# A change to a kernel

A Trainium2 kernel in Tile. Each change is traced through the code before it is run; then its result is given, and at the end why.

## The inputs

From the reference program:

~~~python
D_MODEL = 1024
BATCH = 1
SEQ = 256
DEPTH = 2
HEAD_DIM = 64
A_HEADS = 6
B_HEADS = 5
C_HEADS = 5
MIX_WIDTH = (A_HEADS + B_HEADS + C_HEADS) * HEAD_DIM
DILATED_PATTERNS = ((128, 1), (512, 4), (2048, 16))
MLA_Q_RANK = 256
MLA_KV_RANK = 128
MLA_NOPE_DIM = 64
MLA_ROPE_DIM = 32
MLA_V_DIM = HEAD_DIM
IDX_HEADS = 8
IDX_DIM = 64
IDX_ROPE_DIM = 32
TOPK_MAX = 256
D_FF = 2816
MACARON_WEIGHT = 0.5
N_BUCKETS = 32
MAX_DISTANCE = 128
ROPE_THETA = 10000.0
QBLOCK = 128
RMS_EPS = 1e-6
N_MOD = 9
NEG_INF = -1e30
IN_SPLITS = (A_HEADS * HEAD_DIM, A_HEADS * HEAD_DIM, A_HEADS * HEAD_DIM,
             MLA_Q_RANK, MLA_KV_RANK, MLA_ROPE_DIM,
             C_HEADS * HEAD_DIM, C_HEADS * HEAD_DIM, C_HEADS * HEAD_DIM,
             IDX_HEADS * IDX_DIM, IDX_DIM, IDX_HEADS)
IN_WIDTH = sum(IN_SPLITS)
kernel_name = 'hybrid_dilated_mla_dsa_macaron_adaln'
~~~

The reference program's inputs, by name, type and shape:

~~~text
x: float32 [1, 256, 1024]
c: float32 [1, 1024]
positions: int32 [1, 256]
rel_bias: float32 [32, 11]
ada_w: float32 [2, 1024, 9216]
ada_b: float32 [2, 9216]
norm_ffn1: float32 [2, 1024]
ffn1_w_gu: float32 [2, 1024, 5632]
ffn1_w_down: float32 [2, 2816, 1024]
norm_mix: float32 [2, 1024]
w_in: float32 [2, 1024, 3112]
mla_q_norm: float32 [2, 256]
mla_w_uq: float32 [2, 256, 480]
mla_kv_norm: float32 [2, 128]
mla_w_ukv: float32 [2, 128, 640]
idx_k_norm: float32 [2, 64]
w_out: float32 [2, 1024, 1024]
norm_ffn2: float32 [2, 1024]
ffn2_w_gu: float32 [2, 1024, 5632]
ffn2_w_down: float32 [2, 2816, 1024]
final_norm: float32 [1024]
~~~

## The kernel

This version passes the check below. Parts that the changes do not touch are left out, as marked.

~~~python
from contextlib import ExitStack
import numpy as np
import concourse.bass as bass
import concourse.tile as tile
from concourse import mybir
from concourse._compat import with_exitstack
from concourse.masks import make_identity
F32 = mybir.dt.float32
F32R = mybir.dt.float32r
I32 = mybir.dt.int32
AF = mybir.ActivationFunctionType
ALU = mybir.AluOpType
PSUM = bass.MemoryType.PSUM
DRAM = bass.MemoryType.DRAM
P = 128
DEPTH = 2
D = 1024
KD = D // P
T = 256
NT = T // P
DFF = 2816
NB = DFF // 256
HD = 64
AH, BH, CH = 6, 5, 5
EPS = 1e-6
HP = 400
NEG = -1e30
TOPK = T // 4
IDXH = 8
QA, KA, VA, CQ, CKV, KR, QC, KC, VC, IQ, IK, IW = (
    0, 384, 768, 1152, 1408, 1536, 1568, 1888, 2208, 2528, 3040, 3104)
IN_W = 3112
G1W = 488
SH1, SC1, G1, SH2, SC2, G2, SH3, SC3, G3 = range(9)
MOD_COLS = (SH1, SC1, SH2, SC2, SH3, SC3)
NCOLS = 8 + DEPTH * 24 + DEPTH * len(MOD_COLS) * KD
ROPE_INV = [1.0, 0.5623413324356079, 0.3162277638912201, 0.17782793939113617,
# ... lines 38 to 40 left out
BUCKET_FIRST = [0, 1, 2, 3, 4, 5, 6, 7, 8, 9, 10, 11, 12, 13, 14, 15,
                16, 19, 21, 24, 27, 31, 35, 40, 46, 52, 59, 67, 77, 87, 99, 113]
def ada_unit(l, v, i):
    return ("kc", "ada_w", l, (2 * i, 2 * i + 2), [(v * D, D)])
def gu_unit(name, l, b, side):
    if b == 0:
        return ("kc", name, l, (4 * side, 4 * side + 4), [(0, 256), (DFF, 256)])
    return ("ck", name, l, (0, KD), [(side * DFF + b * 256, 256)])
def dn_unit(name, l, b):
    return ("kc", name, l, (2 * b, 2 * b + 2), [(0, D)])
def win_unit(l, kind, ks, segs):
    return (kind, "w_in", l, ks, segs)
def wo_unit(l, c0, c1):
    return ("rows", "w_out", l, (c0, c1), [(0, D)])
def up_unit(l, part):
    return ("up", part, l, None, None)
def unit_len(u):
    kind, name, l, ks, segs = u
    if kind == "up":
        return 2 * 480 if name == "uq" else 640
    if kind == "rows":
        return 2 * D
    return (ks[1] - ks[0]) * sum(n for _, n in segs)
def unit_data(u, inp):
# ... lines 65 to 67 left out
    if kind == "up":
        return inp["mla_w_ukv"][l].reshape(P, BH, 2, HD).transpose(0, 2, 1, 3).reshape(P, -1)
    w = inp[name][l]
    if kind == "rows":
# ... lines 72 to 78 left out
def g1_units(l):
    segs = [(CQ, 384), (IK, 64), (KR, 32), (IW, 8)]
    return [win_unit(l, "kc", (0, 4), segs), win_unit(l, "kc", (4, 8), segs)]
def g2_units(l):
    return [win_unit(l, "kc", (0, 4), [(IQ, 512)]), win_unit(l, "kc", (4, 8), [(IQ, 512)])]
def c_units(l):
    return [win_unit(l, "ck", (0, 8), [(QC, 256)]), win_unit(l, "ck", (0, 8), [(QC + 256, 256)]),
            win_unit(l, "ck", (0, 8), [(QC + 512, 256)]), win_unit(l, "kc", (0, 8), [(VC + 128, 192)])]
def a_units(l):
    return [win_unit(l, "ck", (0, 8), [(QA + P * j, P), (KA + P * j, P)]) for j in range(3)]
def av_units(l):
    return [win_unit(l, "kc", (0, 4), [(VA, 384)]), win_unit(l, "kc", (4, 8), [(VA, 384)])]
WO_ORDER = [(3, 4), (5, 6), (7, 0), (1, 2)]
class Stream:
    def __init__(self):
        self.units = []
    def add(self, u):
        self.units.append(u)
def spread(n, parts, i):
    return n * (i + 1) // parts - n * i // parts
@with_exitstack
def trunk(ctx, tc, stream, x, cols, rows, positions, rel_bias, ada_b, final_norm, onehot, addc, inv, out, order):
    nc = tc.nc
    V, S, G, PE, SY = nc.vector, nc.scalar, nc.gpsimd, nc.tensor, nc.sync
    cst = ctx.enter_context(tc.tile_pool(name="cst", bufs=1))
    wk = ctx.enter_context(tc.tile_pool(name="wk", bufs=2))
    ps = ctx.enter_context(tc.tile_pool(name="ps", bufs=4, space=PSUM))
    dr = ctx.enter_context(tc.tile_pool(name="dr", bufs=1, space=DRAM))
    off = [0]
    cnt = [0]
    def nm(s):
        cnt[0] += 1
        return f"{s}_{cnt[0]}"
    def load(u, tag="raw"):
        n = unit_len(u)
        if tag == "raw":
            t = wk.tile([P, 2048], F32, tag="raw", name=nm("raw"), bufs=3)
        else:
            t = x4(nm("up"))
        SY.dma_start(t[:, :n], stream[off[0]:off[0] + P * n].rearrange("(p n) -> p n", p=P))
        off[0] += P * n
        order.append(u)
        return t
    def x4(name, dt=F32):
        return wk.tile([P, D], dt, tag="x4", name=name, bufs=9)
    def split(src, big=False):
        n = src.shape[1]
        if big:
            hi, lo = x4(nm("xhi"), F32R), x4(nm("xlo"), F32R)
        else:
            hi = wk.tile([P, 1024], F32R, tag="hi", name=nm("hi"), bufs=6)
            lo = wk.tile([P, 1024], F32R, tag="lo", name=nm("lo"), bufs=6)
        S.copy(hi[:, :n], src)
        V.tensor_sub(lo[:, :n], src, hi[:, :n].bitcast(F32))
        return hi, lo
    def split_unit(t, n, big=False):
        h = n // 2
        return [split(t[:, 0:h], big), split(t[:, h:n], big)]
    def psB():
        return ps.tile([P, 512], F32, tag="B", name=nm("pb"))
    def psA():
        return ps.tile([P, 512], F32, tag="A", name=nm("pa"))
    def mm3(o, a, b, asl, bsl, first, last):
        ah, al = a
        bh, bl = b
        PE.matmul(o, ah[asl], bh[bsl], start=first, stop=False)
        PE.matmul(o, ah[asl], bl[bsl], start=False, stop=False)
        PE.matmul(o, al[asl], bh[bsl], start=False, stop=last)
    h = []
    for t in range(NT):
        ht = cst.tile([P, D], F32, name=f"h{t}")
        h.append(ht)
    colt = cst.tile([P, NCOLS], F32, name="colt")
    SY.dma_start(colt, cols)
    pos_i = cst.tile([P, NT], I32, name="pos_i")
    SY.dma_start(pos_i, positions)
    invt = cst.tile([P, 16], F32, name="invt")
    SY.dma_start(invt, bass.AP(tensor=inv.tensor, offset=inv.offset, ap=[[0, P], [1, 16]]))
    ident = cst.tile([P, P], F32, name="ident")
    make_identity(nc, ident)
    identr = cst.tile([P, P], F32R, name="identr")
    V.tensor_copy(identr, ident)
    ones_f = wk.tile([P, T], F32, tag="sil", name="ones_f")[:, 0:P]
    V.memset(ones_f, 1.0)
    ones_c = cst.tile([P, 1], F32, name="ones_c")
    V.memset(ones_c, 1.0)
    ones_r = cst.tile([P, P], F32R, name="ones_r")
    V.tensor_copy(ones_r, ones_f)
    mhalf = cst.tile([P, 4], F32, name="mhalf")
    V.memset(mhalf, -0.5)
    invn = cst.tile([P, 3], F32, name="invn")
    for i, w in enumerate((256, 128, 64)):
        V.memset(invn[:, i:i + 1], 1.0 / w)
    cond = cst.tile([P, KD], F32, name="cond")
    S.activation(cond, colt[:, 0:8], AF.Silu)
    def rsqrt(dst, src):
        G.tensor_tensor(dst, src, mhalf[:, :src.shape[1]], op=ALU.pow)
    cosf = cst.tile([P, NT, 32], F32, name="cosf")
    sinf = cst.tile([P, NT, 32], F32, name="sinf")
    def rope_tables():
        pos = cst.tile([P, NT], F32, name="pos")
        V.tensor_copy(pos, pos_i)
        a = cst.tile([P, NT, 16], F32, name="rt_a")
        k = cst.tile([P, NT, 16], F32, name="rt_k")
        kh = cst.tile([P, NT, 16], F32, name="rt_kh")
        kl = cst.tile([P, NT, 16], F32, name="rt_kl")
        for t in range(NT):
            V.tensor_scalar(a[:, t], invt, pos[:, t:t + 1], None, op0=ALU.mult)
        magic = 1.5 * 2.0 ** 23
        two_pi = 2.0 * np.pi
        def bits(v, n):
            e = np.floor(np.log2(abs(v)))
            q = 2.0 ** (e - n + 1)
            return float(np.round(v / q) * q)
# ... lines 193 to 196 left out
        V.tensor_scalar(k, k, magic, None, op0=ALU.add)
        V.tensor_scalar(k, k, -magic, None, op0=ALU.add)
        V.tensor_scalar(kh, k, 1.0 / 4096.0, None, op0=ALU.mult)
        V.tensor_scalar(kh, kh, magic, None, op0=ALU.add)
        V.tensor_scalar(kh, kh, -magic, None, op0=ALU.add)
        V.tensor_scalar(kh, kh, 4096.0, None, op0=ALU.mult)
# ... lines 203 to 208 left out
        V.tensor_tensor(kl, a, k, op=ALU.max)
# ... lines 210 to 214 left out
    nbias = AH + CH + 1
    biasm = cst.tile([P, nbias, T], F32, name="biasm")
    def bias_tables():
        rb = cst.tile([32, nbias], F32, name="rb")
        V.memset(rb, 0.0)
        G.dma_start(rb[:, 0:AH + CH], rel_bias)
        oh = wk.tile([P, D], F32, tag="tok", name="oh")
# ... lines 222 to 225 left out
        g = wk.tile([P, D], F32, tag="tok", name="gtab")
        G.dma_start(g[0:nbias, 512:1024], addc)
        V.tensor_add(g[0:nbias, 0:512], p[0:nbias, :], g[0:nbias, 512:1024])
        scr = dr.tile([nbias, 512], F32, name="scr")
        G.dma_start(scr, g[0:nbias, 0:512])
        flip = wk.tile([P, T], F32, tag="sil", name="flip")[:, 0:P]
        G.memset(flip, 0.0)
        G.affine_select(out=flip, in_=flip, compare_op=ALU.not_equal, fill=1.0, base=-(P - 1),
                        pattern=[[1, P]], channel_multiplier=1)
        src = scr[:, :]
        for q in range(nbias // 4):
            s = wk.tile([P, D], F32, tag="tok", name=nm("brev"))
# ... lines 238 to 243 left out
    class Ada:
        def __init__(self, l, v):
            self.l, self.v, self.i = l, v, 0
            self.acc = None
# ... lines 248 to 266 left out
        def finish(self):
            l, v, acc = self.l, self.v, self.acc
            if v in (G1, G2, G3):
                hi, lo = split(acc)
                g = wk.tile([P, D], F32, tag="gate", name=nm("gate"), bufs=1)
# ... lines 272 to 282 left out
            m = wk.tile([P, KD], F32, tag="modc", name=nm("modc"), bufs=8)
# ... lines 284 to 292 left out
    class Jobs:
        def __init__(self, jobs, parts):
            self.q = [Ada(*j) for j in jobs]
            self.n = 4 * len(jobs)
            self.parts, self.i = parts, 0
        def run(self):
            for _ in range(spread(self.n, self.parts, self.i)):
                self.q[0].step()
                if self.q[0].i == 4:
                    self.q.pop(0)
            self.i += 1
    def rstd_of(t, z):
        ss = wk.tile([P, 4], F32, tag="ss", name=nm("ss"), bufs=4)
        for j in range(2):
            js = slice(j * 512, (j + 1) * 512)
            S.activation(z[:, js], h[t][:, js], AF.Square, scale=1.0 / 32.0, accum_out=ss[:, j:j + 1])
        V.scalar_tensor_tensor(ss[:, 2:3], ss[:, 0:1], EPS, ss[:, 1:2], op0=ALU.add, op1=ALU.add)
        rsqrt(ss[:, 3:4], ss[:, 2:3])
        return ss[:, 3:4]
    def norm_a(t, bank=None):
        z = wk.tile([P, D], F32, tag="tok", name=nm("z"))
# ... lines 314 to 326 left out
    def norm_b(t, nT, z, pp, a, sh):
        for j in range(2):
            for c in range(4):
                k = 4 * j + c
                o = z[:, k * P:(k + 1) * P]
                if j == 0:
                    V.tensor_scalar(o, pp[j][:, c * P:(c + 1) * P], a[:, k:k + 1], sh[:, k:k + 1],
                                    op0=ALU.mult, op1=ALU.add)
                else:
                    S.activation(o, pp[j][:, c * P:(c + 1) * P], AF.Identity, bias=sh[:, k:k + 1], scale=a[:, k:k + 1])
            zz = z[:, j * 512:(j + 1) * 512].rearrange("p (c t) -> p c t", c=4)
            hs = nT[0][:, 4 * j:4 * j + 4, t * P:(t + 1) * P]
            S.copy(hs, zz)
            V.tensor_sub(nT[1][:, 4 * j:4 * j + 4, t * P:(t + 1) * P], zz, hs.bitcast(F32))
    def norm(l, vsc, vsh, early=None):
        nT = [wk.tile([P, KD, T], F32R, tag=f"nT{i}", name=nm("nT"), bufs=1) for i in range(2)]
        def one(t):
            with tc.high_priority(offset=HP):
                z, pp = norm_a(t) if early is None else early[t]
                norm_b(t, nT, z, pp, mods[l, vsc], mods[l, vsh])
        return nT, [lambda t=t: one(t) for t in range(NT)]
    def residual(t, j, acc, g):
        z = wk.tile([P, T * 2], F32, tag="rz", name=nm("rz"))
        js = slice(j * 512, (j + 1) * 512)
        with tc.high_priority(offset=HP):
            V.tensor_tensor(z, acc[t][j], g[:, js], op=ALU.mult)
            V.tensor_add(h[t][:, js], h[t][:, js], z)
    def rowacc(acc, t, js_, a, w, first, last):
        ts_ = slice(t * P, (t + 1) * P)
        for x, y in ((0, 0), (0, 1), (1, 0)):
            for j in js_:
                PE.matmul(acc[t][j], a[x][:, ts_], w[y][:, j * 512:(j + 1) * 512],
                          start=first and x + y == 0, stop=last and x == 1)
    def chunk_tile():
        return (wk.tile([P, T], F32R, tag="chh", name=nm("chh"), bufs=6),
                wk.tile([P, T], F32R, tag="chl", name=nm("chl"), bufs=6))
    def ffn(l, wgu, wdn, nT, norm_fns, jobs, gate_v, first=False):
        acc = [[None, None], [None, None]]
        skew = 2
        gu_units_, dn_units_, act = {}, {}, {}
        def get_gu(b):
            if b not in gu_units_:
                gg = split_unit(load(gu_unit(wgu, l, b, 0)), 2048)
                uu = split_unit(load(gu_unit(wgu, l, b, 1)), 2048)
                gu_units_[b] = (gg, uu)
            return gu_units_[b]
        def gu_mm(p, f):
            gg, uu = get_gu(f // 2)
            for w, o in ((gg[f % 2], 0), (uu[f % 2], 256)):
                for k in range(KD):
                    mm3(p[:, o:o + T], w, (nT[0][:, k], nT[1][:, k]), (slice(None), slice(k * P, (k + 1) * P)),
                        slice(None), k == 0, k == KD - 1)
        def gu_rows(t):
            p = psB()
            ws = [w for side in get_gu(0) for w in side]
            for k in range(KD):
                a = [n[:, k, t * P:(t + 1) * P] for n in nT]
                cs = slice((k % 2) * 512, (k % 2 + 1) * 512)
                mm3(p, a, ws[k // 2], slice(None), (slice(None), cs), k == 0, k == KD - 1)
            sil = wk.tile([P, T], F32, tag="sil", name=nm("sil"))
            S.activation(sil, p[:, 0:256], AF.Silu)
            pr = wk.tile([P, T], F32, tag="pr", name=nm("pr"))
            V.tensor_tensor(pr, sil, p[:, 256:512], op=ALU.mult)
            return pr
        def gu_act(p, f):
            sil = wk.tile([P, T], F32, tag="sil", name=nm("sil"))
            S.activation(sil, p[:, 0:256], AF.Silu)
            pr = wk.tile([P, T], F32, tag="pr", name=nm("pr"))
            V.tensor_tensor(pr, sil, p[:, 256:512], op=ALU.mult)
            ch = chunk_tile()
            S.copy(ch[0], pr)
            V.tensor_sub(ch[1], pr, ch[0].bitcast(F32))
            act[f] = ch
        def down(f, t, js_):
            rowacc(acc, t, js_, act[f], dn_units_[f // 2][f % 2], f == 0, f == 2 * NB - 1)
        for t in range(NT):
            norm_fns[t]()
        pr = [gu_rows(t) for t in range(NT)]
        for f in range(2):
            p = psB()
            for t in range(NT):
                PE.transpose(p[:, t * P:(t + 1) * P], pr[t][:, f * P:(f + 1) * P], ident)
            act[f] = chunk_tile()
            S.copy(act[f][0], p[:, 0:T])
            V.tensor_sub(act[f][1], p[:, 0:T], act[f][0].bitcast(F32))
        for b in range(NB):
            get_gu(b)
            for f in (2 * b, 2 * b + 1):
                if b:
                    p = psB()
                    gu_mm(p, f)
                    with tc.high_priority(offset=HP):
                        gu_act(p, f)
            dn_units_[b] = split_unit(load(dn_unit(wdn, l, b)), 2048, b >= NB - skew)
            jobs.run()
            if b == 6 and first:
                bias_tables()
                rope_tables()
            if b == 1:
                for t in range(NT):
                    for j in range(2):
                        acc[t][j] = psA()
            for bd in ([NB - skew - 1] if b == NB - 1 else [b - 1] if 1 <= b < NB - skew else []):
                for f in (2 * bd, 2 * bd + 1):
                    for t in range(NT):
                        down(f, t, range(2))
        for t in range(NT):
            for j in range(2):
                for f in range(2 * (NB - skew), 2 * NB):
                    down(f, t, [j])
                residual(t, j, acc, mods[l, gate_v])
    def rope_inplace(xv, t, g):
        ta = wk.tile([P, T], F32, tag="sil", name=nm("ta"))
        tb = wk.tile([P, T], F32, tag="pr", name=nm("tb"))
        t1 = ta[:, 0:32 * g].rearrange("p (g d) -> p g d", g=g)
        t2 = tb[:, 0:32 * g].rearrange("p (g d) -> p g d", g=g)
        V.tensor_tensor(t1, xv, cosf[:, t, None, :].to_broadcast([P, g, 32]), op=ALU.mult)
        V.tensor_tensor(t2[:, :, 0:16], xv[:, :, 16:32], sinf[:, t, None, 0:16].to_broadcast([P, g, 16]), op=ALU.mult)
        V.tensor_tensor(t2[:, :, 16:32], xv[:, :, 0:16], sinf[:, t, None, 16:32].to_broadcast([P, g, 16]), op=ALU.mult)
        V.tensor_add(xv, t1, t2)
    def mixer(l, nT, norm_fns, jobs):
        sl = slice(None)
        gains = wk.tile([P, 448], F32, tag="gains", name=nm("gains"), bufs=1)
        SY.dma_start(gains, bass.AP(tensor=rows.tensor, offset=rows.offset + l * 448, ap=[[0, P], [1, 448]]))
        def tok_proj(p, t, ws, w0, width):
            k = 0
            nk = sum(n for _, n in ws)
            for w, n in ws:
                for i in range(n):
                    a = (nT[0][:, k, t * P:(t + 1) * P], nT[1][:, k, t * P:(t + 1) * P])
                    wv = w0(i)
                    PE.matmul(p, a[0], w[0][:, wv], start=(k == 0), stop=False)
                    PE.matmul(p, a[0], w[1][:, wv], start=False, stop=False)
                    PE.matmul(p, a[1], w[0][:, wv], start=False, stop=(k == nk - 1))
                    k += 1
        def kc_split(units):
            ws = []
            for u in units:
                n = unit_len(u)
                nk = u[3][1] - u[3][0]
                for w in split_unit(load(u), n):
                    ws.append((w, nk // 2))
            return ws, n // nk
        def tok_full(t, units_ws, width):
            p = psA()
            tok_proj(p[:, 0:width], t, units_ws, lambda i: slice(i * width, (i + 1) * width), width)
            return p
        norm_fns[0]()
        w1, wd1 = kc_split(g1_units(l))
        kn, iw = [], []
        ikr, cqk = [], []
        norm_fns[1]()
        for t in range(NT):
            p = tok_full(t, w1, wd1)
            st = wk.tile([P, 12], F32, tag="st", name=nm("st"), bufs=2)
            cc = wk.tile([P, 488], F32, tag="cc", name=nm("cc"), bufs=2)
            for i, (a, b) in enumerate(((0, 256), (256, 384), (384, 448))):
                S.activation(cc[:, a:b], p[:, a:b], AF.Square, accum_out=st[:, i:i + 1])
            V.tensor_tensor(st[:, 3:6], st[:, 0:3], invn, op=ALU.mult)
            V.tensor_scalar(st[:, 6:9], st[:, 3:6], EPS, None, op0=ALU.add)
            rsqrt(st[:, 9:12], st[:, 6:9])
            for i, (a, b) in enumerate(((0, 256), (256, 384), (384, 448))):
                V.scalar_tensor_tensor(cc[:, a:b], p[:, a:b], st[:, 9 + i:10 + i], gains[:, a:b],
                                       op0=ALU.mult, op1=ALU.mult)
            S.copy(cc[:, 448:480], p[:, 448:480])
            S.activation(cc[:, 480:488], p[:, 480:488], AF.Copy, scale=float(IDXH ** -0.5 * HD ** -0.5))
            rope_inplace(bass.AP(tensor=cc.tensor, offset=cc[:, 384:385].offset, ap=[cc[:, 384:385].ap[0], [64, 2], [1, 32]]), t, 2)
            cqk.append(cc)
            rep = wk.tile([P, T], F32, tag="sil", name=nm("rep"))[:, 0:P].rearrange("p (a b) -> p a b", a=2)
            V.tensor_copy(rep, cc[:, None, 384:448].to_broadcast([P, 2, HD]))
            ikr.append(rep)
        w2, wd2 = kc_split(g2_units(l))
        tok = []
        for t in range(NT):
            tk = wk.tile([P, D], F32, tag="tok", name=nm("iqq"))
            p = tok_full(t, w2, wd2)
            S.copy(tk[:, 0:512], p)
            rope_inplace(tk[:, 0:512].rearrange("p (g d) -> p g d", g=8)[:, :, 0:32], t, 8)
            tok.append(tk)
        uq = load(up_unit(l, "uq"), "acc")
        ukv = load(up_unit(l, "ukv"), "acc")
        c4 = x4(nm("cT"))
        cT = c4[:, 0:768].rearrange("p (c t) -> p c t", c=3)
        ikT = c4[:, 768:1024]
        for t in range(NT):
            ts_ = slice(t * P, (t + 1) * P)
            p = psB()
            for i in range(3):
                PE.transpose(p[:, i * P:(i + 1) * P], cqk[t][:, i * P:(i + 1) * P], ident)
            PE.transpose(p[:, 384:512], ikr[t].rearrange("p a b -> p (a b)"), ident)
            S.copy(cT[:, :, ts_], p[:, 0:384].rearrange("p (c t) -> p c t", c=3))
            V.tensor_copy(ikT[:, ts_], p[:, 384:512])
        iqT = x4(nm("iqT")).rearrange("p (c t) -> p c t", c=4)
        for t in range(NT):
            p = psB()
            for i in range(4):
                PE.transpose(p[:, i * P:(i + 1) * P], tok[t][:, i * P:(i + 1) * P], ident)
            S.copy(iqT[:, :, t * P:(t + 1) * P], p.rearrange("p (c t) -> p c t", c=4))
        work = wk.tile([P, 384], F32, tag="work", name=nm("work"), bufs=1)
        msk = wk.tile([P, 384], F32R, tag="msk", name=nm("msk"), bufs=1)
        causal = biasm[:, nbias - 1, :]
        for hh in range(IDXH):
            hs = slice((hh % 2) * 64, (hh % 2) * 64 + 64)
            p = psB()
            PE.matmul(p[:, 0:128], iqT[hs, hh // 2, 0:128], ikT[hs, 0:128], start=True, stop=True)
            PE.matmul(p[:, 128:384], iqT[hs, hh // 2, 128:256], ikT[hs, 0:256], start=True, stop=True)
            rel = wk.tile([P, 384], F32, tag="neg", name=nm("rel"), bufs=2)
            S.activation(rel, p[:, 0:384], AF.Relu)
            for t, (a, b) in enumerate(((0, 128), (128, 384))):
                other = causal[:, 128:256] if t == 0 else causal
                V.scalar_tensor_tensor(work[:, a:b], rel[:, a:b], cqk[t][:, 480 + hh:481 + hh],
                                       other if hh == 0 else work[:, a:b], op0=ALU.mult, op1=ALU.add)
        m8 = wk.tile([P, 2, 8], F32, tag="m8", name=nm("m8"), bufs=1)
        for r in range(TOPK // 8):
            for t, (a, b) in enumerate(((0, 128), (128, 384))):
                V.max(m8[:, t], work[:, a:b])
                V.match_replace(work[:, a:b], m8[:, t], work[:, a:b], -3.4e38)
        V.tensor_scalar(msk, work, -3.2e38, -(2.0 ** 100), op0=ALU.is_gt, op1=ALU.mult)
        ktok, vB = [], x4(nm("vB"))[:, 0:768].rearrange("p (t c) -> p t c", t=NT)
        for t in range(NT):
            ts_ = slice(t * P, (t + 1) * P)
            p = psA()
            for i in range(2):
                PE.matmul(p[:, 0:480], cT[:, i, ts_], uq[:, i * 480:(i + 1) * 480], start=(i == 0), stop=(i == 1))
            S.activation(tok[t][:, 512:992], p[:, 0:480], AF.Copy, scale=float(96 ** -0.5))
            rope_inplace(tok[t][:, 512:992].rearrange("p (g d) -> p g d", g=BH)[:, :, 64:96], t, BH)
            kt = wk.tile([P, 480], F32, tag="ktok", name=nm("ktok"), bufs=2)
            ktv = kt.rearrange("p (g d) -> p g d", g=BH)
            p = psA()
            PE.matmul(p[:, 0:320], cT[:, 2, ts_], ukv[:, 0:320], start=True, stop=True)
            S.copy(ktv[:, :, 0:64], p[:, 0:320].rearrange("p (g d) -> p g d", g=BH))
            p = psA()
            PE.matmul(p[:, 0:320], cT[:, 2, ts_], ukv[:, 320:640], start=True, stop=True)
            S.copy(vB[:, t, 0:320], p[:, 0:320])
            V.tensor_copy(ktv[:, :, 64:96], cqk[t][:, None, 448:480].to_broadcast([P, BH, 32]))
            ktok.append(kt)
        def wchunk(p, w, c0):
            for k in range(KD):
                mm3(p[:, c0:c0 + 256], w, (nT[0][:, k], nT[1][:, k]), (sl, slice(k * P, (k + 1) * P)), sl,
                    k == 0, k == KD - 1)
        def qk_tiles():
            return [c for n in ("q", "k") for x in [x4(nm(n))] for c in (x[:, 0:256], x[:, 256:512], x[:, 512:768])]
        cu = c_units(l)
        cw = []
        for u in cu[:3]:
            cw += split_unit(load(u), 2048)
        qkC = qk_tiles()
        for i in range(5):
            p = psA()
            wchunk(p, cw[i], 0)
            if i < 2:
                S.activation(qkC[i], p[:, 0:256], AF.Copy, scale=0.125)
                continue
            for half in range(2):
                src = p[half * 64:half * 64 + 64, 0:256]
                s = 2 * i + half
                if s < CH:
                    S.activation(qkC[s // 2][(s % 2) * 64:(s % 2) * 64 + 64, :], src, AF.Copy, scale=0.125)
                else:
                    j = s - CH
                    V.tensor_copy(qkC[3 + j // 2][(j % 2) * 64:(j % 2) * 64 + 64, :], src)
        cv = [(w, 4) for w in split_unit(load(cu[3]), 8 * 192)]
        vC = x4(nm("vC"))[:, 0:768].rearrange("p (t c) -> p t c", t=NT)
        for t in range(NT):
            p = psA()
            tok_proj(p[:, 0:128], t, [(cw[5], 8)], lambda i: slice(i * 128, (i + 1) * 128), 128)
            tok_proj(p[:, 128:320], t, cv, lambda i: slice(i * 192, (i + 1) * 192), 192)
            S.copy(vC[:, t, 0:320], p[:, 0:320])
        otok = []
        def head(qT, kT, v, hv, bias, use_mask, hout):
            p = psB()
            PE.matmul(p[:, 0:128], qT[:, 0:128], kT[:, 0:128], start=True, stop=not use_mask)
            if use_mask:
                PE.matmul(p[:, 0:128], identr, msk[:, 0:128], start=False, stop=True)
            PE.matmul(p[:, 128:384], qT[:, 128:256], kT[:, 0:256], start=True, stop=not use_mask)
            if use_mask:
                PE.matmul(p[:, 128:384], identr, msk[:, 128:384], start=False, stop=True)
            neg = wk.tile([P, 384], F32, tag="neg", name=nm("neg"), bufs=2)
            sm = wk.tile([P, 6], F32, tag="sm", name=nm("sm"), bufs=4)
            for t, (a, b) in enumerate(((0, 128), (128, 384))):
                V.tensor_tensor_reduce(out=neg[:, a:b], in0=p[:, a:b], in1=bias[:, 128:256] if t == 0 else bias,
                                       op0=ALU.add, op1=ALU.min, scale=-1.0, scalar=3.0e38, accum_out=sm[:, t:t + 1])
            pe = wk.tile([P, 384], F32, tag="pe", name=nm("pe"), bufs=2)
            for t, (a, b) in enumerate(((0, 128), (128, 384))):
                S.activation(pe[:, a:b], neg[:, a:b], AF.Exp, bias=sm[:, t:t + 1], scale=-1.0,
                             accum_out=sm[:, 2 + t:3 + t])
            V.reciprocal(sm[:, 4:6], sm[:, 2:4])
            pt = psB()
            for i in range(3):
                PE.transpose(pt[:, i * P:(i + 1) * P], pe[:, i * P:(i + 1) * P], ident)
            pT = wk.tile([P, 384], F32, tag="pT", name=nm("pT"), bufs=2)
            if hout % 2:
                S.copy(pT, pt[:, 0:384])
            else:
                V.tensor_copy(pT, pt[:, 0:384])
            hv = slice(hv * HD, (hv + 1) * HD)
            PE.matmul(p[:, 384:448], pT[:, 0:128], v[:, 0, hv], start=True, stop=True)
            PE.matmul(p[:, 448:512], pT[:, 128:256], v[:, 0, hv], start=True, stop=False)
            PE.matmul(p[:, 448:512], pT[:, 256:384], v[:, 1, hv], start=False, stop=True)
            if not otok:
                for t in range(NT):
                    otok.append(wk.tile([P, D], F32, tag="tok", name=nm("otok")))
            for t in range(NT):
                V.tensor_scalar(otok[t][:, hout * HD:(hout + 1) * HD], p[:, 384 + t * HD:448 + t * HD],
                                sm[:, 4 + t:5 + t], None, op0=ALU.mult)
        qkB = []
        for hh in range(BH):
            p = psB()
            for t in range(NT):
                PE.transpose(p[0:96, t * P:(t + 1) * P], tok[t][:, 512 + hh * 96:512 + (hh + 1) * 96], ident)
                PE.transpose(p[0:96, 256 + t * P:256 + (t + 1) * P], ktok[t][:, hh * 96:(hh + 1) * 96], ident)
            qk = wk.tile([96, 512], F32, tag="qkB", name=nm("qkB"), bufs=3)
            S.copy(qk, p[0:96, :])
            qkB.append(qk)
        au = a_units(l)
        qkA = qk_tiles()
        def a_chunk(j):
            w = split_unit(load(au[j]), 2048)
            if j < 2:
                jobs.run()
            p = psA()
            wchunk(p, w[0], 0)
            wchunk(p, w[1], 256)
            S.activation(qkA[j], p[:, 0:256], AF.Copy, scale=0.125)
            V.tensor_copy(qkA[3 + j], p[:, 256:512])
        def headB(i):
            head(qkB[i][:, 0:256], qkB[i][:, 256:512], vB, i, causal, False, AH + i)
        def headC(i):
            hs = slice((i % 2) * 64, (i % 2) * 64 + 64)
            head(qkC[i // 2][hs, :], qkC[3 + i // 2][hs, :], vC, i, biasm[:, AH + i, :], True, AH + BH + i)
        def headA(i):
            hs = slice((i % 2) * 64, (i % 2) * 64 + 64)
            head(qkA[i // 2][hs, :], qkA[3 + i // 2][hs, :], vA, i, biasm[:, i, :], False, i)
        a_chunk(0)
        headB(0)
        headB(1)
        a_chunk(1)
        headB(2)
        headB(3)
        a_chunk(2)
        headB(4)
        headC(0)
        av, wda = kc_split(av_units(l))
        vA = x4(nm("vA"))[:, 0:768].rearrange("p (t c) -> p t c", t=NT)
        for t in range(NT):
            p = tok_full(t, av, wda)
            S.copy(vA[:, t, :], p[:, 0:384])
        for i in range(1, CH):
            headC(i)
        acc = [[psA() for _ in range(2)] for _ in range(NT)]
        seq = [c for pr in WO_ORDER for c in pr]
        oT, wo = {}, {}
        def prep(ci):
            c = seq[ci]
            if ci % 2 == 0:
                u = wo_unit(l, *WO_ORDER[ci // 2])
                wo[ci], wo[ci + 1] = split_unit(load(u), 2048, ci == 6)
            p = psB()
            for t in range(NT):
                PE.transpose(p[:, t * P:(t + 1) * P], otok[t][:, c * P:(c + 1) * P], ident)
            chn = chunk_tile()
            S.copy(chn[0], p[:, 0:256])
            V.tensor_sub(chn[1], p[:, 0:256], chn[0].bitcast(F32))
            oT[ci] = chn
        def wout(ci, t, js_):
            rowacc(acc, t, js_, oT[ci], wo[ci], ci == 0, ci == 7)
        for ci in range(5):
            headA(ci)
            prep(ci)
            for t in range(NT):
                wout(ci, t, range(2))
        headA(5)
        for ci in range(5, 8):
            prep(ci)
        for t in range(NT):
            for j in range(2):
                for ci in (5, 6, 7):
                    wout(ci, t, [j])
                residual(t, j, acc, mods[l, G2])
    start = Jobs([(0, SC1), (0, SH1)], 2)
    start.run()
    for t in range(NT):
        SY.dma_start(h[t], x[t * P:(t + 1) * P, :])
    early = [norm_a(t, psA) for t in range(NT)]
    start.run()
    plan = {(0, 1): [(0, G1), (0, SC2), (0, SH2), (0, SC3)], (0, 2): [(0, SH3), (0, G2)],
            (0, 3): [(0, G3), (1, SC1), (1, SH1), (1, SC2), (1, SH2)],
            (1, 1): [(1, G1), (1, SC3), (1, SH3)], (1, 2): [(1, G2)], (1, 3): [(1, G3)]}
    for l in range(DEPTH):
# ... lines 716 to 721 left out
        ffn(l, "ffn2_w_gu", "ffn2_w_down", nT, fns, Jobs(plan[l, 3], NB), G3)
    fn = x4("fn")
    SY.dma_start(fn, bass.AP(tensor=final_norm.tensor, offset=final_norm.offset, ap=[[0, P], [1, D]]))
    for t in range(NT):
        z = wk.tile([P, D], F32, tag="tok", name=nm("fz"))
        r = rstd_of(t, z)
        for j in range(2):
            js = slice(j * 512, (j + 1) * 512)
            V.scalar_tensor_tensor(z[:, js], h[t][:, js], r, fn[:, js], op0=ALU.mult, op1=ALU.mult)
            SY.dma_start(out[t * P:(t + 1) * P, js], z[:, js])
def shape_tables():
    i = np.arange(512)
    d = 255 - i
    bucket = np.searchsorted(np.asarray(BUCKET_FIRST), np.maximum(d, 0), side="right") - 1
    onehot = ((bucket[None, :] == np.arange(32)[:, None]) & (d >= 0)[None, :]).astype(np.float32)
    cnt = (d >= 0) * ((d <= 128).astype(int) + (d % 4 == 0) + (d % 16 == 0))
    la = np.where(cnt > 0, np.log(np.maximum(cnt, 1)), NEG).astype(np.float32)
    lc = np.where(d >= 0, 0.0, NEG).astype(np.float32)
    return onehot, np.stack([la] * AH + [lc] * (CH + 1))
def build(order, arrays, out_shape):
    import concourse.bacc as bacc
    nc = bacc.Bacc("TRN2", target_bir_lowering=False, num_devices=1)
    aps = {n: nc.dram_tensor(f"in_{n}_dram", s, mybir.dt.from_np(np.dtype(t)), kind="ExternalInput").ap()
           for n, (s, t) in arrays.items()}
    o = nc.dram_tensor("out_0_dram", out_shape, F32, kind="ExternalOutput").ap()
    with tile.TileContext(nc, schedule_with_timeline_sim=True) as tc:
        trunk(tc, aps["stream"], aps["x"], aps["cols"], aps["rows"], aps["positions"], aps["rel_bias"],
              aps["ada_b"], aps["final_norm"], aps["onehot"], aps["addc"], aps["inv"], o, order)
    return nc
_STREAM_LEN = DEPTH * (D * 9 * D + 2 * (D * 2 * DFF + DFF * D) + D * IN_W + D * D + 256 * 480 + 128 * 640)
# ... lines 752 to 782 left out
~~~

## The check

Each version is built for the chip and then run in the instruction-level simulator with its race detector on. The run must end, and the outputs must be finite and agree with the reference within bounds. A version can fail by a data race, a semaphore race, a deadlock, NaN or inf, wrong values, a read of memory that it has not written, or a refusal by the build. The simulator fills memory that was never written with NaN and refuses most reads of bytes that still belong to an earlier tile. Tile gives a tile its slot at its first write; tiles of one tag take their slots in the order in which the code first writes them, while other ready work may be reordered; a deadlock over slots is found when the kernel is built.

## Change 1, to the kernel above

~~~diff
--- before.py
+++ after.py
@@ -88,7 +88,7 @@
     return [win_unit(l, "ck", (0, 8), [(QA + P * j, P), (KA + P * j, P)]) for j in range(3)]
 def av_units(l):
     return [win_unit(l, "kc", (0, 4), [(VA, 384)]), win_unit(l, "kc", (4, 8), [(VA, 384)])]
-WO_ORDER = [(3, 4), (5, 6), (7, 0), (1, 2)]
+WO_ORDER = [(0, 1), (2, 3), (4, 5), (6, 7)]
 class Stream:
     def __init__(self):
         self.units = []
@@ -435,15 +435,20 @@
                 for f in range(2 * (NB - skew), 2 * NB):
                     down(f, t, [j])
                 residual(t, j, acc, mods[l, gate_v])
-    def rope_inplace(xv, t, g):
-        ta = wk.tile([P, T], F32, tag="sil", name=nm("ta"))
-        tb = wk.tile([P, T], F32, tag="pr", name=nm("tb"))
+    def rope_inplace(xv, t, g, eng=None):
+        E = eng or V
+        if eng is None:
+            ta = wk.tile([P, T], F32, tag="sil", name=nm("ta"))
+            tb = wk.tile([P, T], F32, tag="pr", name=nm("tb"))
+        else:
+            ta = wk.tile([P, 384], F32, tag="pe", name=nm("tab"))
+            tb = ta[:, 192:384]
         t1 = ta[:, 0:32 * g].rearrange("p (g d) -> p g d", g=g)
         t2 = tb[:, 0:32 * g].rearrange("p (g d) -> p g d", g=g)
-        V.tensor_tensor(t1, xv, cosf[:, t, None, :].to_broadcast([P, g, 32]), op=ALU.mult)
-        V.tensor_tensor(t2[:, :, 0:16], xv[:, :, 16:32], sinf[:, t, None, 0:16].to_broadcast([P, g, 16]), op=ALU.mult)
-        V.tensor_tensor(t2[:, :, 16:32], xv[:, :, 0:16], sinf[:, t, None, 16:32].to_broadcast([P, g, 16]), op=ALU.mult)
-        V.tensor_add(xv, t1, t2)
+        E.tensor_tensor(t1, xv, cosf[:, t, None, :].to_broadcast([P, g, 32]), op=ALU.mult)
+        E.tensor_tensor(t2[:, :, 0:16], xv[:, :, 16:32], sinf[:, t, None, 0:16].to_broadcast([P, g, 16]), op=ALU.mult)
+        E.tensor_tensor(t2[:, :, 16:32], xv[:, :, 0:16], sinf[:, t, None, 16:32].to_broadcast([P, g, 16]), op=ALU.mult)
+        E.tensor_tensor(xv, t1, t2, op=ALU.add)
     def mixer(l, nT, norm_fns, jobs):
         sl = slice(None)
         gains = wk.tile([P, 448], F32, tag="gains", name=nm("gains"), bufs=1)
@@ -522,26 +527,27 @@
             for i in range(4):
                 PE.transpose(p[:, i * P:(i + 1) * P], tok[t][:, i * P:(i + 1) * P], ident)
             S.copy(iqT[:, :, t * P:(t + 1) * P], p.rearrange("p (c t) -> p c t", c=4))
+        causal = biasm[:, nbias - 1, :]
         work = wk.tile([P, 384], F32, tag="work", name=nm("work"), bufs=1)
         msk = wk.tile([P, 384], F32R, tag="msk", name=nm("msk"), bufs=1)
-        causal = biasm[:, nbias - 1, :]
-        for hh in range(IDXH):
-            hs = slice((hh % 2) * 64, (hh % 2) * 64 + 64)
-            p = psB()
-            PE.matmul(p[:, 0:128], iqT[hs, hh // 2, 0:128], ikT[hs, 0:128], start=True, stop=True)
-            PE.matmul(p[:, 128:384], iqT[hs, hh // 2, 128:256], ikT[hs, 0:256], start=True, stop=True)
-            rel = wk.tile([P, 384], F32, tag="neg", name=nm("rel"), bufs=2)
-            S.activation(rel, p[:, 0:384], AF.Relu)
-            for t, (a, b) in enumerate(((0, 128), (128, 384))):
-                other = causal[:, 128:256] if t == 0 else causal
-                V.scalar_tensor_tensor(work[:, a:b], rel[:, a:b], cqk[t][:, 480 + hh:481 + hh],
-                                       other if hh == 0 else work[:, a:b], op0=ALU.mult, op1=ALU.add)
-        m8 = wk.tile([P, 2, 8], F32, tag="m8", name=nm("m8"), bufs=1)
-        for r in range(TOPK // 8):
-            for t, (a, b) in enumerate(((0, 128), (128, 384))):
-                V.max(m8[:, t], work[:, a:b])
-                V.match_replace(work[:, a:b], m8[:, t], work[:, a:b], -3.4e38)
-        V.tensor_scalar(msk, work, -3.2e38, -(2.0 ** 100), op0=ALU.is_gt, op1=ALU.mult)
+        def index_scores():
+            for hh in range(IDXH):
+                hs = slice((hh % 2) * 64, (hh % 2) * 64 + 64)
+                p = psB()
+                PE.matmul(p[:, 0:128], iqT[hs, hh // 2, 0:128], ikT[hs, 0:128], start=True, stop=True)
+                PE.matmul(p[:, 128:384], iqT[hs, hh // 2, 128:256], ikT[hs, 0:256], start=True, stop=True)
+                rel = wk.tile([P, 384], F32, tag="neg", name=nm("rel"), bufs=2)
+                S.activation(rel, p[:, 0:384], AF.Relu)
+                for t, (a, b) in enumerate(((0, 128), (128, 384))):
+                    other = causal[:, 128:256] if t == 0 else causal
+                    V.scalar_tensor_tensor(work[:, a:b], rel[:, a:b], cqk[t][:, 480 + hh:481 + hh],
+                                           other if hh == 0 else work[:, a:b], op0=ALU.mult, op1=ALU.add)
+            m8 = wk.tile([P, 2, 8], F32, tag="m8", name=nm("m8"), bufs=1)
+            for r in range(TOPK // 8):
+                for t, (a, b) in enumerate(((0, 128), (128, 384))):
+                    V.max(m8[:, t], work[:, a:b])
+                    V.match_replace(work[:, a:b], m8[:, t], work[:, a:b], -3.4e38)
+            V.tensor_scalar(msk, work, -3.2e38, -(2.0 ** 100), op0=ALU.is_gt, op1=ALU.mult)
         ktok, vB = [], x4(nm("vB"))[:, 0:768].rearrange("p (t c) -> p t c", t=NT)
         for t in range(NT):
             ts_ = slice(t * P, (t + 1) * P)
@@ -549,7 +555,7 @@
             for i in range(2):
                 PE.matmul(p[:, 0:480], cT[:, i, ts_], uq[:, i * 480:(i + 1) * 480], start=(i == 0), stop=(i == 1))
             S.activation(tok[t][:, 512:992], p[:, 0:480], AF.Copy, scale=float(96 ** -0.5))
-            rope_inplace(tok[t][:, 512:992].rearrange("p (g d) -> p g d", g=BH)[:, :, 64:96], t, BH)
+            rope_inplace(tok[t][:, 512:992].rearrange("p (g d) -> p g d", g=BH)[:, :, 64:96], t, BH, G)
             kt = wk.tile([P, 480], F32, tag="ktok", name=nm("ktok"), bufs=2)
             ktv = kt.rearrange("p (g d) -> p g d", g=BH)
             p = psA()
@@ -558,7 +564,7 @@
             p = psA()
             PE.matmul(p[:, 0:320], cT[:, 2, ts_], ukv[:, 320:640], start=True, stop=True)
             S.copy(vB[:, t, 0:320], p[:, 0:320])
-            V.tensor_copy(ktv[:, :, 64:96], cqk[t][:, None, 448:480].to_broadcast([P, BH, 32]))
+            G.tensor_copy(ktv[:, :, 64:96], cqk[t][:, None, 448:480].to_broadcast([P, BH, 32]))
             ktok.append(kt)
         def wchunk(p, w, c0):
             for k in range(KD):
@@ -568,15 +574,15 @@
             return [c for n in ("q", "k") for x in [x4(nm(n))] for c in (x[:, 0:256], x[:, 256:512], x[:, 512:768])]
         cu = c_units(l)
         cw = []
-        for u in cu[:3]:
-            cw += split_unit(load(u), 2048)
         qkC = qk_tiles()
-        for i in range(5):
+        def c_chunk(i):
+            if i % 2 == 0:
+                cw.extend(split_unit(load(cu[i // 2]), 2048))
             p = psA()
             wchunk(p, cw[i], 0)
             if i < 2:
                 S.activation(qkC[i], p[:, 0:256], AF.Copy, scale=0.125)
-                continue
+                return
             for half in range(2):
                 src = p[half * 64:half * 64 + 64, 0:256]
                 s = 2 * i + half
@@ -584,16 +590,16 @@
                     S.activation(qkC[s // 2][(s % 2) * 64:(s % 2) * 64 + 64, :], src, AF.Copy, scale=0.125)
                 else:
                     j = s - CH
-                    V.tensor_copy(qkC[3 + j // 2][(j % 2) * 64:(j % 2) * 64 + 64, :], src)
-        cv = [(w, 4) for w in split_unit(load(cu[3]), 8 * 192)]
-        vC = x4(nm("vC"))[:, 0:768].rearrange("p (t c) -> p t c", t=NT)
-        for t in range(NT):
-            p = psA()
-            tok_proj(p[:, 0:128], t, [(cw[5], 8)], lambda i: slice(i * 128, (i + 1) * 128), 128)
-            tok_proj(p[:, 128:320], t, cv, lambda i: slice(i * 192, (i + 1) * 192), 192)
-            S.copy(vC[:, t, 0:320], p[:, 0:320])
+                    S.copy(qkC[3 + j // 2][(j % 2) * 64:(j % 2) * 64 + 64, :], src)
+        def c_values():
+            cv = [(w, 4) for w in split_unit(load(cu[3]), 8 * 192)]
+            for t in range(NT):
+                p = psA()
+                tok_proj(p[:, 0:128], t, [(cw[5], 8)], lambda i: slice(i * 128, (i + 1) * 128), 128)
+                tok_proj(p[:, 128:320], t, cv, lambda i: slice(i * 192, (i + 1) * 192), 192)
+                S.copy(vC[:, t, 0:320], p[:, 0:320])
         otok = []
-        def head(qT, kT, v, hv, bias, use_mask, hout):
+        def head(qT, kT, v, hv, bias, use_mask, hout, ptbank=psB):
             p = psB()
             PE.matmul(p[:, 0:128], qT[:, 0:128], kT[:, 0:128], start=True, stop=not use_mask)
             if use_mask:
@@ -611,14 +617,11 @@
                 S.activation(pe[:, a:b], neg[:, a:b], AF.Exp, bias=sm[:, t:t + 1], scale=-1.0,
                              accum_out=sm[:, 2 + t:3 + t])
             V.reciprocal(sm[:, 4:6], sm[:, 2:4])
-            pt = psB()
+            pt = ptbank()
             for i in range(3):
                 PE.transpose(pt[:, i * P:(i + 1) * P], pe[:, i * P:(i + 1) * P], ident)
             pT = wk.tile([P, 384], F32, tag="pT", name=nm("pT"), bufs=2)
-            if hout % 2:
-                S.copy(pT, pt[:, 0:384])
-            else:
-                V.tensor_copy(pT, pt[:, 0:384])
+            S.copy(pT, pt[:, 0:384])
             hv = slice(hv * HD, (hv + 1) * HD)
             PE.matmul(p[:, 384:448], pT[:, 0:128], v[:, 0, hv], start=True, stop=True)
             PE.matmul(p[:, 448:512], pT[:, 128:256], v[:, 0, hv], start=True, stop=False)
@@ -629,51 +632,33 @@
             for t in range(NT):
                 V.tensor_scalar(otok[t][:, hout * HD:(hout + 1) * HD], p[:, 384 + t * HD:448 + t * HD],
                                 sm[:, 4 + t:5 + t], None, op0=ALU.mult)
-        qkB = []
-        for hh in range(BH):
+        qkB = {}
+        def qk_headB(hh):
             p = psB()
             for t in range(NT):
                 PE.transpose(p[0:96, t * P:(t + 1) * P], tok[t][:, 512 + hh * 96:512 + (hh + 1) * 96], ident)
                 PE.transpose(p[0:96, 256 + t * P:256 + (t + 1) * P], ktok[t][:, hh * 96:(hh + 1) * 96], ident)
             qk = wk.tile([96, 512], F32, tag="qkB", name=nm("qkB"), bufs=3)
             S.copy(qk, p[0:96, :])
-            qkB.append(qk)
+            qkB[hh] = qk
         au = a_units(l)
         qkA = qk_tiles()
         def a_chunk(j):
             w = split_unit(load(au[j]), 2048)
-            if j < 2:
-                jobs.run()
             p = psA()
             wchunk(p, w[0], 0)
             wchunk(p, w[1], 256)
             S.activation(qkA[j], p[:, 0:256], AF.Copy, scale=0.125)
-            V.tensor_copy(qkA[3 + j], p[:, 256:512])
+            S.copy(qkA[3 + j], p[:, 256:512])
         def headB(i):
-            head(qkB[i][:, 0:256], qkB[i][:, 256:512], vB, i, causal, False, AH + i)
+            head(qkB[i][:, 0:256], qkB[i][:, 256:512], vB, i, causal, False, AH + i, psA)
         def headC(i):
             hs = slice((i % 2) * 64, (i % 2) * 64 + 64)
             head(qkC[i // 2][hs, :], qkC[3 + i // 2][hs, :], vC, i, biasm[:, AH + i, :], True, AH + BH + i)
         def headA(i):
             hs = slice((i % 2) * 64, (i % 2) * 64 + 64)
-            head(qkA[i // 2][hs, :], qkA[3 + i // 2][hs, :], vA, i, biasm[:, i, :], False, i)
-        a_chunk(0)
-        headB(0)
-        headB(1)
-        a_chunk(1)
-        headB(2)
-        headB(3)
-        a_chunk(2)
-        headB(4)
-        headC(0)
-        av, wda = kc_split(av_units(l))
-        vA = x4(nm("vA"))[:, 0:768].rearrange("p (t c) -> p t c", t=NT)
-        for t in range(NT):
-            p = tok_full(t, av, wda)
-            S.copy(vA[:, t, :], p[:, 0:384])
-        for i in range(1, CH):
-            headC(i)
-        acc = [[psA() for _ in range(2)] for _ in range(NT)]
+            head(qkA[i // 2][hs, :], qkA[3 + i // 2][hs, :], vA, i, biasm[:, i, :], False, i, psA)
+        acc = [[None, None], [None, None]]
         seq = [c for pr in WO_ORDER for c in pr]
         oT, wo = {}, {}
         def prep(ci):
@@ -690,12 +675,36 @@
             oT[ci] = chn
         def wout(ci, t, js_):
             rowacc(acc, t, js_, oT[ci], wo[ci], ci == 0, ci == 7)
-        for ci in range(5):
-            headA(ci)
+        a_chunk(0)
+        for i in range(BH):
+            qk_headB(i)
+            headB(i)
+            if i == 1:
+                a_chunk(1)
+            if i == 3:
+                a_chunk(2)
+        index_scores()
+        av, wda = kc_split(av_units(l))
+        vA = x4(nm("vA"))[:, 0:768].rearrange("p (t c) -> p t c", t=NT)
+        for t in range(NT):
+            p = tok_full(t, av, wda)
+            S.copy(vA[:, t, :], p[:, 0:384])
+        for i in range(AH):
+            headA(i)
+            if i < 5:
+                c_chunk(i)
+            if i < 2:
+                jobs.run()
+        vC = x4(nm("vC"))[:, 0:768].rearrange("p (t c) -> p t c", t=NT)
+        c_values()
+        for t in range(NT):
+            for j in range(2):
+                acc[t][j] = psA()
+        for ci in range(CH):
+            headC(ci)
             prep(ci)
             for t in range(NT):
                 wout(ci, t, range(2))
-        headA(5)
         for ci in range(5, 8):
             prep(ci)
         for t in range(NT):
~~~

### Trace

1. Hunks in order.
- `WO_ORDER`: `seq` becomes 0..7, changing which `otok` columns each `prep` reads.
- `rope_inplace`: with `eng`, the scratch is one tag `pe` tile; `t1` takes columns 0:160 and `t2` 192:352.
- `index_scores()`: now called after the B heads; reads `iqT`, `ikT`, `cqk`; writes `work`, `msk`.
- B rope and the `ktv` copy move to GpSimd.
- `c_chunk`, `c_values`: deferred; tags `raw`, `hi`, `lo`, `x4`, PSUM A; one copy moves to ScalarE.
- `head`: `pt` comes from `ptbank` (tag A for heads A and B); `pT` always on ScalarE.
- `qk_headB`: per head, tag `qkB`; `jobs.run()` leaves `a_chunk`.
- Schedule: B heads, index, `vA`, A heads with C chunks and jobs, `vC`, four `acc`, C heads with `prep` and `wout`.

2. GpSimd operands. `tok`, `cosf`, `sinf`, `ta`, `ktv` and `cqk` are all SBUF fp32 starting at partition 0. The Trainium skill, "GPSIMD Engine Reference", says GpSimd has no PSUM access and that core k works on its own 16 partitions. Each rope instruction reads only the partitions its own core wrote, so the cross-core warning does not arise. `t1` and `t2` do not overlap. The new call `wk.tile([P, 384], F32, tag="pe", name=nm("tab"))` takes the pool's `bufs=2`, equal to the `bufs=2` in `head`. Both scratch tiles die at their last `E.tensor_tensor`. This closes.

3. Are `otok` columns written before `prep` reads them? `prep(c)` reads columns `c * P:(c + 1) * P`, which are heads 2c and 2c+1. Heads 0–5 are A, 6–10 are B, 11–15 are C. `prep(0)` to `prep(4)` need heads 0–9, all written before the C loop. `prep(5)` to `prep(7)` need heads 10–15 and follow `headC(4)`. `ci == 0` and `ci == 7` remain first and last. `msk` is written in `index_scores()` before `headC(0)`. Data order holds.

4. Tag `tok`, two slots. `tok[0]` and `tok[1]` hold both slots. They are read by the `iqT` transposes and by `PE.transpose(p[0:96, ...], tok[t][:, 512 + hh * 96:...], ident)` in every `qk_headB(hh)`. Both are therefore released only after `qk_headB(4)`'s transposes. `otok` has the same tag: `wk.tile([P, D], F32, tag="tok", name=nm("otok"))`. Its first write is `V.tensor_scalar(otok[t][:, hout * HD:...], p[:, 384 + t * HD:...], ...)` at the end of `headB(0)`. That write now stands in the code before `qk_headB(1)` to `qk_headB(4)`. It must wait for `qk_headB(4)`. The question is whether `qk_headB(4)` can get a PSUM slot while that write waits.

5. Tag B, four slots (`bufs=4`), in the order written. With `pt` on tag A, the tag-B tiles in the loop are q0, h0, q1, h1, q2, h2, q3, h3, q4, h4. Here q is `p` of `qk_headB` and h is `p` of `head`.
- A q tile is freed by `S.copy(qk, p[0:96, :])`.
- An h tile is freed only by its closing `V.tensor_scalar` into `otok`, so no h is freed before q4's transposes.
- Trip 0: q0 taken and freed; h0 held. One held.
- Trip 1: q1 passes; h1 held. Two held.
- Trip 2: q2 passes; h2 held. Three held.
- Trip 3: q3 takes the fourth slot; its copy needs a `qkB` slot. `qkB[0]` to `qkB[2]` are read only by the two score matmuls of h0 to h2, which have run, so the copy passes and q3 is freed. h3 takes the fourth slot. Four held.
- Trip 4: q4 needs a fifth slot.

6. Could q4 go ahead of h3? Tiles of one tag are first written in code order, and h3's first matmul is written before q4's first transpose. So h3 takes its slot first. The cycle is then closed:
- q4's transposes wait for a B slot.
- The slots of h0 to h3 wait for their `otok` writes.
- The `otok` writes wait for a `tok` slot.
- The `tok` slots wait for q4's transposes.

Tag `sm` shows the same count: `bufs=4`, and each `sm` is read by `sm[:, 4 + t:5 + t]` in the blocked write. Four heads fit, so `sm` does not stop the loop earlier; B is the tag that binds. In the old code the loop `for hh in range(BH)` wrote all five q tiles before h0, so q4 stood ahead of every h in tag B order. The removed block carried that ordering.

7. Tag `x4`, nine slots, as a second check. First writes in order: `uq`, `ukv`, `c4`, `iqT`, `vB`, then `qkA` q and k in `a_chunk(0)`: seven. `qkC` is first written in `c_chunk(0)` and `c_chunk(2)`. `uq` and `ukv` die after the `ktok` loop; `c4`, `iqT` after `index_scores()`; `vB` after `headB(4)`. Later come `vA`, two `qkC`, `vC` and the four of `prep(6)`'s big split. At that point the A tiles are dead. The mixer's own tiles never exceed nine. What `Ada.step` and `finish` hold in `x4` is left out and is not counted.

8. Tags `hi`, `lo`, six slots each. `c_chunk(0)` makes `cw[0]`, `cw[1]`; `c_chunk(2)` two more; `c_chunk(4)` makes `cw[4]`, `cw[5]`; `cv` adds two. `cw[5]` with two `cv` halves is three live in `c_values`. `wo[0]` to `wo[5]`: `wo[4]`, `wo[5]` load at ci = 4, after earlier ones have readers in code. The printed tiles fit.

9. Tag A, four slots. `pt` tiles of heads A and B die at `S.copy(pT, ...)`. The four `acc` tiles are first written in `wout(0, ...)`, after `c_values`, and `headC` keeps `pt` on B. With `prep`, that loop uses three B tiles per trip, each freed within its trip since `otok` exists by then. Tag `neg`: `rel` now follows the B heads' `neg`, each freed by its `Exp`. Tag `cc`: `cqk` lives until `index_scores()`, with no new `cc` tile in between. `jobs.run()` still runs twice. None of these blocks.

10. Weighing. The cycle of steps 4 to 6 follows from slot counts and code order alone, so it arises on every schedule, in layer 0's mixer at `qk_headB(4)`. A slot deadlock is found when the kernel is built, before any value, race or uninitialised read could be checked. The GpSimd moves, the column order and the other tags close. A refusal of a GpSimd operand at build remains a small possibility that no printed line supports. The forecast is a deadlock between tag `tok` and PSUM tag B.

Verdict before the run: it deadlocks (chance of passing: 5 in 100).

### Result

The version deadlocked.

~~~text
DeadlockException: Deadlock detected!
Tile otok_441_2653 (needed by I-2655, InstTensorScalarPtr from kernel.py::633) is waiting for a slot of tag 'tok' of pool 'wk' (bufs=2); all of that tag's slots are held by iqq_394_2426, iqq_398_2459.
Tile pb_479_2866 (needed by I-2867, InstMatmult from kernel.py::639) is waiting for a slot of tag 'B' of pool 'ps' (bufs=4); all of that tag's slots are held by pb_435_2633, pb_445_2664, pb_459_2754, pb_467_2783.
Tile raw_533_3129 (needed by I-3130, InstDMACopy from kernel.py::118) is waiting for a slot of tag 'raw' of pool 'wk' (bufs=3); all of that tag's slots are held by raw_530_3117, raw_531_3121, raw_532_3125.
If the tiles on a line above must be live at the same time, raise bufs= for their tag or give some of them another tag.
  line 779, in kernel: nc = build(order, specs, (T, D))
  line 756, in build: with tile.TileContext(nc, schedule_with_timeline_sim=True) as tc:
~~~

## Trying a fix

Steps 4 to 6 found this cycle. The otok_441_2653 write (line 633) needs a tok slot from iqq_394_2426 or iqq_398_2459; q4, pb_479_2866 (line 639), needs a B slot from pb_435_2633, pb_445_2664, pb_459_2754 or pb_467_2783, the first four head tiles. raw_533_3129 likely waits downstream.

~~~diff
--- before.py
+++ after.py
@@ -677,7 +677,10 @@
             rowacc(acc, t, js_, oT[ci], wo[ci], ci == 0, ci == 7)
         a_chunk(0)
+        for i in range(3):
+            qk_headB(i)
         for i in range(BH):
-            qk_headB(i)
             headB(i)
+            if i + 3 < BH:
+                qk_headB(i + 3)
             if i == 1:
                 a_chunk(1)
~~~

Tag B now sees q0, q1, q2, h0, q3, h1, q4. At q4 only h0 and h1 hold slots, so its transposes run and release tag tok. The three qkB slots suffice, since q3 and q4 reuse those read by the score matmuls of h0 and h1. The printed tiles of x4, hi, A and sm fit. The risk left is a hidden fault in the moved jobs, whose Ada.step and finish are partly left out, or in the moved C work. Chance of passing: 84 in 100.

The patched version passed the check.

The run confirms that writing q4 ahead of h2 removes the cycle and that the check finds no second fault behind it; the patched version was not run on a chip. The patch cures the fault for the check. It gives up only the strict pairing of `qk_headB(i)` with `headB(i)`: three calls of `qk_headB` now stand before `headB(0)`, and all five before `headB(2)`. The C work, the moved jobs and the GpSimd lines stay. That the `raw` wait was downstream was a guess marked likely, resting on left-out lines; it is gone too.

## Why change 1 failed

The rule that decides the case is the check's own: tiles of one tag are first written in code order, so a later tile cannot pass an earlier one of its tag. Before the change, all five transpose tiles stood ahead of every head tile in tag B, so `tok` could be released before its slots were needed for `otok`.

On a chip. The build stops while the instructions are being ordered, so no program exists and nothing reaches a chip.

The trace in hindsight. The forecast was right. Steps 4 to 6 decided it, and the message names both waits. Step 7 left `Ada.step` and `finish` uncounted because lines of both are left out; the verdict did not rest on them, and the pass shows that they bring no slot deadlock in the patched version. The trace did not foresee the `raw` wait. The doubt in step 10 about GpSimd operands is settled for the build and the simulator, since the patched version keeps those lines; the chip is not run.

To carry over. When a producer loop is interleaved with its consumers, find any output tile that shares a tag with an input the last producer still reads. Then count, for each tag that a later producer still needs a slot of, how many slots the consumers hold while that output waits.
